# A change to a kernel

A Trainium2 kernel in raw Bass. Each change is traced through the code before it is run; then its result is given, and at the end why.

## The inputs

From the reference program:

~~~python
D_MODEL = 1024
BATCH = 1
SEQ = 512
DEPTH = 1
DEC_BATCH = 8
DEC_SEQ = 1
PAST_LEN = 4096
PAGE_SIZE = 128
A_HEADS = 8
A_HEAD_DIM = 64
A_WIDTH = A_HEADS * A_HEAD_DIM
DECAY_RANK = 64
ICLR_RANK = 64
GATE_RANK = 128
GN_EPS = 64e-5
B_HEADS = 8
B_HEAD_DIM = 64
B_WIDTH = B_HEADS * B_HEAD_DIM
Q_BLOCK = 128
SHIFT_COLS = 3 * A_WIDTH + DECAY_RANK + ICLR_RANK + GATE_RANK
FOX_COLS = 3 * B_WIDTH + B_HEADS
GATE_COLS = 2 * D_MODEL
IN_COLS = SHIFT_COLS + FOX_COLS + GATE_COLS
A_SPLITS = [A_WIDTH, 2 * A_WIDTH, 3 * A_WIDTH, 3 * A_WIDTH + DECAY_RANK, 3 * A_WIDTH + DECAY_RANK + ICLR_RANK]
PEER_HEADS = 8
PEER_N_KEYS = 128
PEER_N_EXPERTS = PEER_N_KEYS * PEER_N_KEYS
PEER_TOPK = 16
PEER_QDIM = 256
PEER_HALF = PEER_QDIM // 2
PEER_BLOCK = 128
DN_ALPHA = (2.0 * DEPTH) ** 0.25
DN_BETA = (8.0 * DEPTH) ** -0.25
LN_EPS = 1e-5
kernel_name = 'rwkv7_fox_peer_hybrid_step'
~~~

The reference program's inputs, by name, type and shape:

~~~text
x_prompt: float32 [1, 512, 1024]
x_sample: float32 [8, 1, 1024]
cache_k: float32 [1, 320, 128, 8, 64]
cache_v: float32 [1, 320, 128, 8, 64]
cache_logf: float32 [1, 320, 128, 8]
state_wkv: float32 [1, 8, 8, 64, 64]
state_shift: float32 [1, 8, 1792]
page_table: int32 [8, 32]
c_prompt: float32 [1, 1024]
c_sample: float32 [8, 1024]
w_ada: float32 [1, 1024, 6144]
b_ada: float32 [1, 6144]
w_in: float32 [1, 1024, 5384]
mu_shift: float32 [1, 1792]
w0: float32 [1, 512]
w2_decay: float32 [1, 64, 512]
a0: float32 [1, 512]
a2_iclr: float32 [1, 64, 512]
g2_gate: float32 [1, 128, 512]
k_k: float32 [1, 512]
k_a: float32 [1, 512]
r_k: float32 [1, 8, 64]
ln_x_w: float32 [1, 512]
ln_x_b: float32 [1, 512]
b_forget: float32 [1, 8]
w_up_a: float32 [1, 512, 1024]
w_up_b: float32 [1, 512, 1024]
w_o: float32 [1, 1024, 1024]
ln1_g: float32 [1, 1024]
ln1_b: float32 [1, 1024]
peer_wq: float32 [1, 1024, 2048]
peer_keys1: float32 [1, 128, 128]
peer_keys2: float32 [1, 128, 128]
peer_u: float32 [1, 16384, 1024]
peer_v: float32 [1, 16384, 1024]
ln2_g: float32 [1, 1024]
ln2_b: float32 [1, 1024]
~~~

## The kernel

This version passes the check below. Parts that the changes do not touch are left out, as marked.

~~~python
from contextlib import ExitStack
import numpy as np
import concourse.bass as bass
from concourse import mybir
P = 128
D = 1024
KD = D // P
T = 512
NT = T // P
NS = 8
TT = T + NS
H = 8
HD = 64
W = H * HD
NC = W // P
SHIFT = 3 * W + 64 + 64 + 128
MS = SHIFT // P
QCOL, KCOL, VCOL, FCOL = SHIFT, SHIFT + W, SHIFT + 2 * W, SHIFT + 3 * W
GCOL = FCOL + H
IN_COLS = GCOL + 2 * D
PAGES = 32
PAGE = 128
POOL = 320
RING = 8
C = 64
NCH = T // C
NG = NCH // 2
LEVELS = 6
PH = 8
KEYS = 128
TOP = 16
SLOTS = PH * TOP
ALPHA = 2.0 ** 0.25
LN_EPS = 1e-5
GN_EPS = 64e-5
DECAY = float(np.exp(-0.5))
SCALE = HD ** -0.5
NEG = -1.0e30
LOW = -3.0e38
CONST = {}
# ... lines 41 to 46 left out
CONST_COLS = _at
CONST_B = CONST["causal"][0]
CONST_C = CONST["headones"][0]
PAR = {}
# ... lines 51 to 55 left out
PAR_ROWS = _at
def constants():
    c = np.zeros((P, CONST_COLS), np.float32)
    p = np.arange(P)
    def put(name, value):
        at, n = CONST[name]
        c[:value.shape[0], at:at + n] = value
# ... lines 63 to 75 left out
    rows = np.zeros((NS + 1, NS + 1, P))
    for n in range(NS + 1):
        rows[n, n] = 1.0
# ... lines 79 to 81 left out
    return c
(LOAD, PROJ, SAMPLE, FOX, PRE, STATE, CHAIN, MIX, OUT, QUERY, PEER) = range(11)
def place_buffers(buffers, limit):
    placed = {}
    for name, n, a, b in sorted(buffers, key=lambda x: -(x[1] + 3200 * (x[3] - x[2]))):
        at, moved = 0, True
        while moved:
            moved = False
            for o, (oat, on, oa, ob) in placed.items():
                if not (b < oa or ob < a) and at < oat + on and oat < at + n:
                    at, moved = oat + on, True
        placed[name] = (at, n, a, b)
        assert at + n <= limit, (name, at + n, limit)
    return placed
BUFFERS = [
    ("const", CONST_B, LOAD, PEER), ("const_b", CONST_C - CONST_B, LOAD, FOX),
    ("const_c", CONST_COLS - CONST_C, PRE, MIX), ("par", PAR_ROWS + 24, LOAD, MIX), ("c_t", KD * 9, LOAD, OUT),
    ("stats", 16, LOAD, PEER), ("eps", 2, LOAD, PEER),
    ("x_rows", NT * D, LOAD, LOAD), ("xs_rows", D, LOAD, LOAD), ("c_rows", 2 * D, LOAD, LOAD),
    ("par_rows", P, LOAD, LOAD), ("shift_rows", SHIFT, LOAD, LOAD), ("shift_t", MS * NS, LOAD, PROJ),
    ("logf_rows", 2 * D, LOAD, LOAD), ("prefix", 2 * D, LOAD, LOAD), ("page_tot", 64, LOAD, LOAD),
    ("ada_t", 16 * 9, LOAD, PROJ), ("ada_rows", 2 * 512, LOAD, LOAD), ("h_t", KD * TT, LOAD, MIX), ("w_f", KD * H, LOAD, PROJ),
    ("wring0", 4096, LOAD, QUERY), ("wring1", 4096, LOAD, QUERY),
    ("mix", MS * TT, PROJ, MIX), ("prev", MS * TT, PROJ, PROJ), ("z9", MS * 9, PROJ, PROJ),
    ("shift_out", 512, PROJ, SAMPLE),
# ... lines 107 to 118 left out
    ("so_rows", W, STATE, MIX), ("vm", 2 * W, CHAIN, CHAIN),
    ("g", 2 * H * P, CHAIN, CHAIN), ("bkn", 2 * NC * P, CHAIN, CHAIN), ("uv", 3 * W, CHAIN, CHAIN),
    ("inv", 2 * NC * C, CHAIN, CHAIN), ("inv_t", 2 * NC * C, CHAIN, CHAIN), ("y", 2 * NC * C, CHAIN, CHAIN),
    ("xt", 2 * NC * C, CHAIN, CHAIN), ("r_sb", NC * C, CHAIN, CHAIN), ("state", NC * C, CHAIN, CHAIN),
    ("o_t", NC * TT, CHAIN, MIX),
    ("n1", NC * TT, MIX, MIX), ("n2", NC * TT, MIX, MIX), ("mixed", KD * TT, MIX, OUT), ("sg", 2 * TT, MIX, MIX),
    ("sgs", KD * NS, MIX, MIX),
    ("x2", NT * D, OUT, OUT), ("xs2", D, OUT, OUT), ("an", 4 * D, OUT, OUT), ("bc", 4 * D, OUT, PEER),
    ("lng", 4 * D, OUT, PEER), ("x1", 5 * D, OUT, PEER), ("h2", 5 * D, OUT, PEER), ("g2s", D, OUT, PEER),
    ("h2_t", KD * TT, OUT, QUERY), ("key_t", 2 * P, OUT, PEER), ("key_rows", 2 * P, OUT, OUT),
    ("qp", 16 * TT, QUERY, PEER), ("ta", 2048, QUERY, PEER), ("tb", 2048, QUERY, PEER),
    ("idx", 5 * SLOTS, QUERY, PEER), ("coef", 5 * SLOTS, QUERY, PEER), ("top", 1552, QUERY, PEER),
    ("rows", RING * D, PEER, PEER), ("diag", RING * P, PEER, PEER), ("stage", 4 * RING, PEER, PEER),
    ("ids_row", NS * PAGES, LOAD, CHAIN), ("ids_col", 2, LOAD, LOAD), ("svalue", 32, STATE, STATE),
    ("so_col", 32, STATE, STATE), ("idx_f", SLOTS, QUERY, PEER), ("idx_s", NS, PEER, PEER),
    ("coef_s", NS * NS, PEER, PEER), ("zero", P, PEER, PEER), ("gelu", 288, PEER, PEER),
]
def psum_jobs():
    jobs = []
    def ring(*names):
        jobs.extend((n, None) for n in names)
    def fixed(bank, name):
        jobs.append((name, bank))
# ... lines 142 to 156 left out
    fixed(7, "lora_s")
    fixed(6, "iclr_s")
    ring(*[f"{x}{c}" for x in ("dec", "iclr", "gate") for c in range(NC)])
    ring(*[f"norm{c}" for c in range(NC)], "norm_s", *[f"bonus{c}" for c in range(NC)], "bonus_s")
    ring(*[f"svec{i}" for i in range(6)], "so")
    for gp in range(NG):
        for n in (2 * gp, 2 * gp + 1):
            ring(f"bk{n}", f"gm{n}_0", f"gm{n}_1")
        for m in (range(0, 3) if gp == 0 else range(2 * gp + 1, 2 * gp + 3)):
            ring(f"vw{m}")
# ... lines 167 to 174 left out
    ring("state", f"vt{NG - 1}")
    ring(*[f"mean{c}" for c in range(NC)], "mean_s", *[f"var{c}" for c in range(NC)], "var_s")
    for br in "AB":
        fixed(6, f"gs{br}")
        fixed(7, f"us{br}")
        ring(*[f"{x}{br}{m}" for m in range(KD) for x in ("g", "u")])
    ring("keys", *[f"{x}{j}" for j in range(8) for x in ("an", "ab")])
    ring(*[f"wo{u}_{t}" for u in range(2) for t in range(NT + 1)])
    ring(*[f"h2{t}_{u}" for t in range(NT) for u in range(2)], "h2s")
    fixed(7, "pqs")
    for m in range(16):
        ring(f"pq{m}")
        if m in (4, 8, 12, 15):
            ring(f"s0_{(m - 1) // 4}")
# ... lines 189 to 197 left out
    for name, bank in jobs:
# ... lines 199 to 203 left out
def hybrid_step(nc, x_prompt, x_sample, cache_k, cache_v, cache_logf, state_wkv, state_shift, page_table,
                c_prompt, c_sample, w_ada, b_ada, w_in, mu_shift, w0, w2_decay, a0, a2_iclr, g2_gate,
                k_k, k_a, r_k, ln_x_w, ln_x_b, b_forget, w_up_a, w_up_b, w_o, ln1_g, ln1_b,
                peer_wq, peer_keys1, peer_keys2, peer_u, peer_v, ln2_g, ln2_b, consts, scratch, scratch_o,
                y_prompt, y_sample, new_k_prompt, new_v_prompt, new_logf_prompt, new_wkv_prompt, new_shift_prompt,
                new_k_sample, new_v_sample, new_logf_sample, new_wkv_sample, new_shift_sample):
    F32 = mybir.dt.float32
    I32 = mybir.dt.int32
    U32 = mybir.dt.uint32
    ALU = mybir.AluOpType
    ACT = mybir.ActivationFunctionType
    AX = mybir.AxisListType
    OFF = bass.IndirectOffsetOnAxis
    ds = bass.ds
    JOB = psum_jobs()
    limit = (nc.sbuf_usable_end - nc.sbuf_base - 64) // 4
    PLACE = place_buffers(BUFFERS, limit)
    ctx = ExitStack()
    with ctx:
        ctx.enter_context(nc.allow_non_contiguous_dma(reason="a page's index a partition"))
        arena = ctx.enter_context(nc.sbuf_tensor("arena", [P, limit], F32))
        bank_of = [ctx.enter_context(nc.psum_tensor(f"bank{i}", [P, 512], F32)) for i in range(8)]
        def sem(name):
            return ctx.enter_context(nc.semaphore(name))
        def buf(name):
            at, n, _, _ = PLACE[name]
            return arena[:, at:at + n]
        def const(name):
            at, n = CONST[name]
            part, base = ("const", 0) if at < CONST_B else ("const_b", CONST_B) if at < CONST_C else ("const_c", CONST_C)
            return buf(part)[:, at - base:at - base + n]
        ident, ones, iota = const("ident"), const("ones"), const("iota")
        rows = const("rows").rearrange("p (n q) -> p n q", n=NS + 1)
        eye = const("eye").rearrange("p (b t) -> p b t", b=NS)
        stats = buf("stats")
        par = buf("par")[:, 0:PAR_ROWS]
        par_more = buf("par")[:, PAR_ROWS:PAR_ROWS + 24]
        one_minus_mu, one_minus_ka = par_more[:, 0:MS], par_more[:, MS:MS + NC]
        def param(name, a=0, b=None):
            at, n = PAR[name]
            return par[:, at + a:at + (n if b is None else b)]
        def blocks(name, n):
            return buf(name).rearrange("p (n x) -> p n x", n=n)
        h_t = blocks("h_t", KD)
        c_t = blocks("c_t", KD)
# ... lines 249 to 258 left out
        def sm(a, b):
            return buf("small")[:, a:b]
# ... lines 261 to 273 left out
        an, bc, lng = buf("an"), blocks("bc", 4), blocks("lng", 4)
# ... lines 275 to 282 left out
        phase_end = sem("phase_end")
# ... lines 284 to 306 left out
        so_in = sem("so_in")
        wkv_stored = sem("wkv_stored")
        an_in = sem("an_in")
        key_in = sem("key_in")
        x2_in = sem("x2_in")
        lng_in = sem("lng_in")
        y_ready = sem("y_ready")
# ... lines 314 to 350 left out
        OUTPUTS = [0]
        TURN = {-1: 0}
# ... lines 353 to 355 left out
        wada = w_ada.rearrange("l (k p) n -> (l p) k n", p=P)
        win = w_in.rearrange("l (k p) n -> (l p) k n", p=P)
        WEIGHTS = [(f"ada{j}", [(wada[:, :, 512 * j:512 * (j + 1)], 0, 512)]) for j in range(4)]
        WEIGHTS += [("q", [(win[:, :, QCOL:QCOL + W], 0, 512)]), ("k", [(win[:, :, KCOL:KCOL + W], 0, 512)]),
                    ("v", [(win[:, :, VCOL:VCOL + W], 0, 512)])]
        WEIGHTS += [(f"z{j}", [(win[:, :, 512 * j:min(512 * (j + 1), SHIFT)], 0, min(512, SHIFT - 512 * j))])
                    for j in range(4)]
        for br, up in (("A", w_up_a), ("B", w_up_b)):
            wup = up.rearrange("l (k p) n -> (l p) k n", p=P)
            g0 = GCOL + (D if br == "B" else 0)
            WEIGHTS += [(f"{br}{j}", [(win[:, :, g0 + 256 * j:g0 + 256 * (j + 1)], 0, 256),
                                      (wup[:, :, 256 * j:256 * (j + 1)], 2048, 256)]) for j in range(4)]
        WEIGHTS += [(f"an{j}", [(wada[:, :, 2 * D + 512 * j:2 * D + 512 * (j + 1)], 0, 512)]) for j in range(8)]
        wov = w_o.rearrange("l (k p) n -> (l p) k n", p=P)
        WEIGHTS += [(f"wo{j}", [(wov[:, :, 512 * j:512 * (j + 1)], 0, 512)]) for j in range(2)]
        wqv = peer_wq.rearrange("l (k p) n -> (l p) k n", p=P)
        WEIGHTS += [(f"wq{j}", [(wqv[:, :, 512 * j:512 * (j + 1)], 0, 512)]) for j in range(4)]
        WJOB = {name: i for i, (name, _) in enumerate(WEIGHTS)}
        def arrivals(i):
            return 16 * sum(len(parts) for j, (_, parts) in enumerate(WEIGHTS[:i + 1]) if j % 2 == i % 2)
        def slot(i, at, k, n):
            return wring[i % 2][:, at:at + k * n].rearrange("p (k n) -> p k n", k=k)
        def full(e, job):
            bank, n = JOB[job]
            e.wait_ge(bank_full[bank], n + 1)
        def read(e, job):
            bank, n = JOB[job]
            e.wait_ge(bank_free[bank], n + 1)
        def bank(job):
            return bank_of[JOB[job][0]]
        def make_link(e, step):
            count = [0]
            def link(ins, job=None, signal=None, at=None):
                if job is not None:
                    ins.then_inc(bank_free[JOB[job][0]], 1)
                    e.wait_ge(bank_free[JOB[job][0]], JOB[job][1] + 1)
                elif signal is not None:
                    ins.then_inc(signal, 1)
                    e.wait_ge(signal, at)
                else:
                    count[0] += 1
                    ins.then_inc(step, 1)
                    e.wait_ge(step, count[0])
            def in_loop(i, turns, per):
                first, k = count[0], [0]
                count[0] += turns * per
                def link_in_loop(ins, wait=True):
                    k[0] += 1
                    assert k[0] <= per
                    ins.then_inc(step, 1)
                    if wait:
                        e.wait_ge(step, i * per + (first + k[0]))
                return link_in_loop
            link.in_loop = in_loop
            return link
        def end_phase(e, phase):
            e.drain().then_inc(phase_end, 1)
            e.wait_ge(phase_end, 3 * (phase + 1))
        def col(name, n, i=0):
            return buf(name)[:, i:i + n]
# ... lines 416 to 422 left out
        def _(sp):
            def load(dst, src, signal):
                sp.dma_start(dst, src).then_inc(signal, 16)
            def store(dst, src):
                sp.dma_start(dst, src).then_inc(stored, 16)
                OUTPUTS[0] += 16
            def weights(*names):
                for name in names:
                    i = WJOB[name]
                    if i >= 2:
                        full(sp, last_use[WEIGHTS[i - 2][0]])
                    for src, at, n in WEIGHTS[i][1]:
                        load(slot(i, at, src.shape[1], n), src, w_in_slot[i % 2])
# ... lines 436 to 451 left out
            load(buf("bf")[0:8, 0:1], b_forget.rearrange("l h -> h l"), forget_in)
            load(buf("bf")[0:8, 8:16], b_forget.to_broadcast([8, H]), forget_in)
            load(buf("w_f").rearrange("p (k n) -> p k n", k=KD), win[:, :, FCOL:FCOL + H], wf_in)
            load(buf("lora")[0:64, 0:512], w2_decay.rearrange("l r n -> (l r) n"), lora_in)
            load(buf("lora")[64:128, 0:512], a2_iclr.rearrange("l r n -> (l r) n"), lora_in)
            load(buf("lora")[:, 512:1024], g2_gate.rearrange("l r n -> (l r) n"), lora_in)
            weights("ada2", "ada3", "q", "k", "v", "z0", "z1", "z2", "z3", "A0", "A1")
            for u in range(4):
                read(sp, f"shift{u}")
                n = min(4, MS - 4 * u) * P
                store(new_shift_sample.rearrange("l b n -> (l b) n")[:, 512 * u:512 * u + n], buf("shift_out")[0:8, 0:n])
                store(new_shift_prompt.rearrange("l b n -> (l b) n")[:, 512 * u:512 * u + n], buf("shift_out")[8:9, 0:n])
                sp.wait_ge(stored, OUTPUTS[0])
                sp.sem_inc(shift_stored, 1)
            nk = new_k_prompt.rearrange("l o (t p) h d -> p (l o t) (h d)", p=P)
            nv = new_v_prompt.rearrange("l o (t p) h d -> p (l o t) (h d)", p=P)
            for t in range(NT):
                read(sp, f"krows{t}")
                store(nk[:, t, :], buf("k_rows"))
                sp.wait_ge(stored, OUTPUTS[0])
                sp.sem_inc(krows_out, 1)
            store(nv, v_rows)
# ... lines 474 to 478 left out
            store(new_logf_sample.rearrange("l b o h -> (l b o) h"), f[0:8, T:TT])
            sp.wait_ge(stored, OUTPUTS[0])
            sp.sem_inc(proj_stored, 1)
            sp.wait_ge(phase_end, 3 * (FOX + 1))
            load(buf("const_c"), consts[:, CONST_C:CONST_COLS], masks_in)
            sp.wait_ge(phase_end, 3 * (PRE + 1))
            load(buf("wkv"), state_wkv.rearrange("l b h (e i) j -> (l b h e) (i j)", e=2), state_in)
            for i in range(6):
                read(sp, f"svec{i}")
            load(scratch.rearrange("k b w -> b k w"), buf("snat")[0:8, :].rearrange("b (k w) -> b k w", k=6), heads_out)
            sp.wait_ge(heads_out, 16)
            heads = scratch.rearrange("k b (h n) -> (b h) k n", h=H)
            for e in range(2):
                load(buf("shead")[e:P:2, :].rearrange("p (k n) -> p k n", k=6), heads, heads_in)
            load(buf("svalue"), scratch[4, :, :].rearrange("b (h e n) -> (b h e) n", h=H, e=2), heads_in)
            sp.wait_ge(wkv_ready, 1)
            store(new_wkv_sample.rearrange("l b h (e i) j -> (l b h e) (i j)", e=2), buf("wkv"))
            sp.wait_ge(wkv_ready, 2)
            load(scratch_o.rearrange("b (h e n) -> (b h e) n", h=H, e=2), buf("so_col"), heads_out)
            sp.wait_ge(heads_out, 32)
            load(buf("so_rows")[0:8, :], scratch_o, so_in)
            sp.wait_ge(stored, OUTPUTS[0])
            sp.sem_inc(wkv_stored, 1)
            read(sp, "state")
            store(new_wkv_prompt.rearrange("l o h i j -> i (l o h) j"),
                  buf("y")[0:64, 0:512].rearrange("i (h j) -> i h j", h=H))
            sp.wait_ge(stored, OUTPUTS[0])
            sp.sem_inc(wkv_stored, 1)
            weights("A2", "A3", "B0", "B1", "B2", "B3", "an0", "an1")
            sp.wait_ge(phase_end, 3 * (MIX + 1))
            load(buf("an")[0:9, :], b_ada[:, 2 * D:6 * D].to_broadcast([9, 4 * D]), an_in)
            load(buf("key_rows")[:, 0:P], peer_keys1.rearrange("l n c -> (l n) c"), key_in)
            load(buf("key_rows")[:, P:2 * P], peer_keys2.rearrange("l n c -> (l n) c"), key_in)
            load(buf("x2").rearrange("p (t d) -> p t d", t=NT), x_prompt.rearrange("o (t p) d -> p (o t) d", p=P), x2_in)
            load(buf("xs2")[0:8, :], x_sample.rearrange("b o d -> b (o d)"), x2_in)
            for i, src in enumerate((ln1_g, ln1_b, ln2_g, ln2_b)):
                load(lng[:, i, :], src.to_broadcast([P, D]), lng_in)
            weights(*[f"an{j}" for j in range(2, 8)], "wo0", "wo1", "wq0", "wq1", "wq2", "wq3")
            for t in range(NT + 1):
                sp.wait_ge(y_ready, t + 1)
                if t < NT:
                    store(y_prompt.rearrange("o (t p) d -> p (o t) d", p=P)[:, t, :], h2[:, t, :])
                else:
                    store(y_sample.rearrange("b o d -> b (o d)"), h2[0:8, NT, :])
            sp.wait_ge(stored, OUTPUTS[0])
        @block.gpsimd
        def _(pool):
            pool.wait_ge(ids_in, 32)
            pages_logf = cache_logf.rearrange("l n s h -> (l n) (s h)")
            for t in range(2):
                nc.gpsimd.indirect_dma_start(buf("logf_rows")[:, t * D:(t + 1) * D], None, pages_logf[:, :],
                                             OFF(ap=buf("ids_col")[:, t:t + 1].bitcast(U32), axis=0)).then_inc(logf_in, 16)
            pool.wait_ge(phase_end, 3 * (LOAD + 1))
            ids = buf("ids_row")[0:1, :].bitcast(I32)
            for past, cache in enumerate((cache_k, cache_v)):
# ... lines 534 to 544 left out
            stage = buf("stage").bitcast(U32)
            pool.wait_ge(phase_end, 3 * (QUERY + 1))
            staged = [0]
            def experts(first, passes):
# ... lines 549 to 571 left out
            for kind in range(2):
                use = TURN[NT] + kind
                for b in range(NS):
                    pool.wait_ge(row_free[b], use + 2)
                    nc.gpsimd.indirect_dma_start(gathered[:, b, :], None, tables[kind][:, :],
                                                 OFF(ap=idx_s[:, b:b + 1], axis=0)).then_inc(row_in[b], 16)
        @block.tensor
        def _(pe):
            mm = nc.tensor.matmul
            def begin(job):
                b, n = JOB[job]
                if n:
                    pe.wait_ge(bank_free[b], n)
                return bank_of[b]
            def end(ins, job):
                ins.then_inc(bank_full[JOB[job][0]], 1)
            def weight(name, k, n, at=0):
                i = WJOB[name]
                pe.wait_ge(w_in_slot[i % 2], arrivals(i))
                return slot(i, at, k, n)
            def product(out, pairs, **more):
                for i, (a, b) in enumerate(pairs):
                    ins = mm(out, a, b, start=i == 0, stop=i == len(pairs) - 1, **more)
                return ins
            def turn(out, in_):
                n = in_.shape[0]
                at = in_.start_partition if isinstance(in_.start_partition, int) else in_.start_partition()
                return nc.tensor.transpose(out, in_, ident[at:at + n, at:at + n])
# ... lines 600 to 606 left out
            def turn_ada(j):
                read(pe, f"ada{j}")
                o = begin(f"adat{j}")
                for m in range(4):
                    ins = turn(o[:, 9 * m:9 * m + 9], buf("ada_rows")[0:9, 512 * (j % 2) + P * m:512 * (j % 2) + P * (m + 1)])
                end(ins, f"adat{j}")
# ... lines 613 to 651 left out
            def rows_s(job, w):
                end(product(begin(job)[0:8, 0:w.shape[2]], [(hs[k], w[:, k, :]) for k in range(KD)]), job)
            def columns(job, w, m):
                end(product(begin(job)[:, :], [(w[:, k, P * m:P * (m + 1)], hp[k]) for k in range(KD)]), job)
# ... lines 656 to 756 left out
            def head_sums(name, src):
                for c in range(NC):
                    end(mm(begin(f"{name}{c}")[:, :], const("headones"), src[:, c, 0:T], start=True, stop=True), f"{name}{c}")
                end(mm(begin(f"{name}_s")[:, 0:NC * NS], const("headones"), src[:, :, T:TT], start=True, stop=True), f"{name}_s")
            pe.wait_ge(squares_ready, 1)
            head_sums("norm", t1)
            pe.wait_ge(rk_product, 1)
            head_sums("bonus", buf("bk")[:, 0:NC * TT].rearrange("p (c t) -> p c t", c=NC))
            end_phase(pe, PRE)
            for i in range(6):
                o = begin(f"svec{i}")
# ... lines 768 to 777 left out
            def channels(gp):
                o = begin(f"vt{gp}")
                for n in (2 * gp, 2 * gp + 1):
                    read(pe, f"vo{n}")
                    for c in range(NC):
                        at = 2 * ((n % 2) * NC + c)
                        ins = mm(o[:, at:at + 2], buf("vm")[0:8, W * (n % 2) + P * c:W * (n % 2) + P * (c + 1)],
                                 ident[0:8, 2 * c:2 * c + 2], start=True, stop=True)
                end(ins, f"vt{gp}")
# ... lines 787 to 824 left out
                def small(job, lhs, rhs):
                    o = begin(job)
                    for q, a in pairs:
                        ins = mm(o[a:a + C, C * q:C * (q + 1)], lhs[a:a + C, q, :], rhs[a:a + C, q, :],
                                 start=True, stop=True)
                    end(ins, job)
# ... lines 831 to 897 left out
            pe.wait_ge(key_in, 32)
            o = begin("keys")
            for i in range(2):
                ins = turn(o[:, P * i:P * (i + 1)], buf("key_rows")[:, P * i:P * (i + 1)])
            end(ins, "keys")
            for j in range(8):
                w = weight(f"an{j}", KD, 512)
                end(product(begin(f"an{j}")[0:9, :], [(c_t[:, k, :], w[:, k, :]) for k in range(KD)]), f"an{j}")
                read(pe, f"an{j}")
                end(mm(begin(f"ab{j}")[:, :], rows[0:9, NS, :], an[0:9, 512 * j:512 * (j + 1)], start=True, stop=True),
                    f"ab{j}")
            for u in range(2):
                w = weight(f"wo{u}", KD, 512)
                for t in range(NT + 1):
                    a, n = (P * t, P) if t < NT else (T, NS)
                    end(product(begin(f"wo{u}_{t}")[0:n, :], [(mixed[:, k, a:a + n], w[:, k, :]) for k in range(KD)]),
                        f"wo{u}_{t}")
            for t in range(NT):
# ... lines 916 to 927 left out
            def key_scores(t, groups=range(4)):
                a, n = (P * t, P) if t < NT else (T, NS)
                for gg in groups:
                    o = begin(f"s{t}_{gg}")
                    for i in range(4):
                        m = 4 * gg + i
                        ins = mm(o[0:n, P * i:P * (i + 1)], qp[:, m, a:a + n], key_t[:, m % 2, :], start=True, stop=True)
                    end(ins, f"s{t}_{gg}")
# ... lines 936 to 986 left out
        def _(act):
            link = make_link(act, scalar_step)
            fn = nc.scalar.activation
            def take(job, out, src, func=ACT.Copy, last=True, **more):
                full(act, job)
                link(fn(out, src, func, **more), job=job if last else None)
# ... lines 993 to 1081 left out
                take(f"iclr{c}", iclr[:, c, 0:T], bank(f"iclr{c}")[:, :], ACT.Sigmoid, bias=param("a0", c, c + 1))
            for c in range(NC):
                take(f"gate{c}", gate[:, c, 0:T], bank(f"gate{c}")[:, :])
            act.wait_ge(norm_ready, 1)
            link(fn(buf("t1"), buf("t1"), ACT.Sqrt), signal=pre_acts, at=1)
            act.wait_ge(logs_ready, 1)
            link(fn(buf("sig"), buf("sig"), ACT.Exp, scale=-DECAY), signal=pre_acts, at=2)
            act.wait_ge(logs_ready, 2)
            link(fn(buf("sig"), buf("iclr"), ACT.Exp, scale=-DECAY))
            link(fn(buf("iclr"), buf("iclr"), ACT.Exp, scale=DECAY), signal=pre_acts, at=3)
            end_phase(act, PRE)
            for i in range(6):
                take(f"svec{i}", buf("snat")[0:8, W * i:W * (i + 1)], bank(f"svec{i}")[0:8, :])
            end_phase(act, STATE)
            take("so", o_t[:, :, T:TT], bank("so")[:, 0:NC * NS].rearrange("p (c b) -> p c b", c=NC))
            def channels(gp):
                o = bank(f"vt{gp}")[:, 0:4 * NC].rearrange("p (b c e) -> p e c b", b=2, e=2)
                for e in range(2):
                    part = slice(C * e, C * (e + 1))
                    take(f"vt{gp}", b_out[part, :, T + 2 * gp:T + 2 * gp + 2], o[part, e, :, :], last=e == 1)
# ... lines 1102 to 1133 left out
            for i, br in enumerate("AB"):
# ... lines 1135 to 1142 left out
                take(f"gs{br}", sgs, bank(f"gs{br}")[:, 0:KD * NS], ACT.Sigmoid)
            end_phase(act, MIX)
            take("keys", buf("key_t"), bank("keys")[:, 0:2 * P])
            for j in range(8):
                take(f"ab{j}", bc[:, j // 2, 512 * (j % 2):512 * (j % 2 + 1)], bank(f"ab{j}")[:, :])
            def root(n, count):
                act.wait_ge(var_ready, count)
                link(fn(stats[0:n, 14:15], stats[0:n, 13:14], ACT.Sqrt, bias=eps[0:n, 0:1]), signal=root_ready, at=count)
# ... lines 1151 to 1158 left out
            def key_scores(t, groups=range(4)):
                n = P if t < NT else NS
                if t >= 2:
                    act.wait_ge(top_done, t - 1)
                for gg in groups:
                    take(f"s{t}_{gg}", buf("ta" if t % 2 == 0 else "tb")[0:n, 512 * gg:512 * (gg + 1)],
                         bank(f"s{t}_{gg}")[0:n, :])
            def gate_exp(t):
                n = P if t < NT else NS
                act.wait_ge(gate_ready, t + 1)
                link(fn(coef[0:n, t, :], coef[0:n, t, :], ACT.Exp), signal=gate_exps, at=t + 1)
            def gelu_exp(t):
                act.wait_ge(gelu_arg, t + 1)
                link(fn(gelu[:, 0:SLOTS], gelu[:, 0:SLOTS], ACT.Tanh, scale=0.7978845608028654), signal=gelu_tanh, at=t + 1)
# ... lines 1173 to 1205 left out
        def _(dve):
# ... lines 1207 to 1209 left out
            MUL, ADD, SUB, MAX, MIN = ALU.mult, ALU.add, ALU.subtract, ALU.max, ALU.min
            def along(x, shape, *axes):
                for a in axes:
                    x = x.unsqueeze(a)
                return x.to_broadcast(shape)
# ... lines 1215 to 1255 left out
                    def page_dot(j):
                        dve.wait_ge(page_loaded[j], b * 64 + gg * 16 + 16)
                        tt(pages[:, j, :], pages[:, j, :], qflat[:, ds(b * W, W)], MUL).then_inc(page_product, 1)
                    def page_sum(j):
                        dve.wait_ge(page_product, b * PAGES + gg * RING + (j + 1))
                        red(scores[:, :, ds(b * PAGES + gg * RING + j, 1)].rearrange("p h o -> p (h o)"),
                            pages[:, j, :].rearrange("p (h d) -> p h d", h=H), AX.X, ADD).then_inc(page_free[j], 1)
# ... lines 1263 to 1312 left out
            NR = NT * H
# ... lines 1314 to 1325 left out
            R, K, V = mix[:, 0:NC, :], mix[:, NC:2 * NC, :], mix[:, 2 * NC:3 * NC, :]
# ... lines 1327 to 1353 left out
            def chunked(x, a=0, b=P):
                return x[a:b, :, 0:T].rearrange("p c (n t) -> p c n t", n=NCH)
# ... lines 1356 to 1376 left out
            S = buf("wkv").rearrange("p (i j) -> p i j", j=HD)
            X = buf("wkv_tmp").rearrange("p (i j) -> p i j", j=HD)
# ... lines 1379 to 1444 left out
                link(ts(n1[:, c, :], n1[:, c, :], param("ln_x_w", c, c + 1), param("ln_x_b", c, c + 1), MUL, ADD))
            link(tt(n1, n1, R, ADD))
            link(tt(o_t, n1, gate, MUL), signal=a_ready, at=1)
            for br in "AB":
                for m in range(KD):
                    read(dve, f"g{br}{m}")
                    full(dve, f"u{br}{m}")
# ... lines 1452 to 1463 left out
                else:
                    link(tt(sgs, sgs, o, MUL))
                    link(tt(mixed[:, :, T:TT], mixed[:, :, T:TT], sgs, ADD), job="usB")
            end_phase(dve, MIX)
            dve.wait_ge(an_in, 16)
            for j in range(8):
                full(dve, f"an{j}")
                part = an[0:9, 512 * j:512 * (j + 1)]
                if j // 2 == 2:
                    link(tt(part, part, bank(f"an{j}")[0:9, :], ADD))
                    link(nc.vector.tensor_scalar_add(part, part, 1.0), job=f"an{j}")
                else:
                    link(tt(part, part, bank(f"an{j}")[0:9, :], ADD), job=f"an{j}")
            link(nc.vector.tensor_copy(buf("g2s")[0:8, :], an[0:8, 3 * D:4 * D]))
            dve.wait_ge(x2_in, 32)
            dve.wait_ge(lng_in, 64)
            norms = [0]
            def layer_norm(x, n, i):
                norms[0] += 1
                for u in range(2):
                    link(nc.vector.bn_stats(stats[0:n, 6 * u:6 * u + 6], x[:, 512 * u:512 * (u + 1)]))
                link(nc.vector.bn_aggr(stats[0:n, 12:14], stats[0:n, 0:12]), signal=var_ready, at=norms[0])
                dve.wait_ge(root_ready, norms[0])
                link(nc.vector.reciprocal(stats[0:n, 15:16], stats[0:n, 14:15]))
                link(ts(x, x, stats[0:n, 12:13], stats[0:n, 15:16], SUB, MUL))
                link(tt(x, x, lng[0:n, i, :], MUL))
                return tt(x, x, lng[0:n, i + 1, :], ADD)
            def mod(i, t, n):
                return bc[:, i, :] if t < NT else an[0:8, i * D:(i + 1) * D]
            read(dve, "ab7")
            for u in range(2):
                for t in range(NT + 1):
                    n = P if t < NT else NS
                    full(dve, f"wo{u}_{t}")
                    part = slice(512 * u, 512 * (u + 1))
                    link(tt(x1[0:n, t, part], bank(f"wo{u}_{t}")[0:n, :], mod(0, t, n)[:, part], MUL), job=f"wo{u}_{t}")
            for t in range(NT + 1):
# ... lines 1501 to 1508 left out
            def field(at, n):
                return top[:, at:at + n]
# ... lines 1511 to 1519 left out
            def top16(link, values, indices, src, spare):
                rows = range(src.shape[1])
                steps = (lambda i: nc.vector.max(values[:, i, 0:8], src[:, i, :]),
                         lambda i: nc.vector.max_index(indices[:, i, 0:8], values[:, i, 0:8], src[:, i, :]),
                         lambda i: nc.vector.match_replace(spare[:, i, :], values[:, i, 0:8], src[:, i, :], LOW),
                         lambda i: nc.vector.max(values[:, i, 8:16], spare[:, i, :]),
                         lambda i: nc.vector.max_index(indices[:, i, 8:16], values[:, i, 8:16], spare[:, i, :]))
                for step in steps:
                    dve.sem_inc(sort_tick, 1)
                    for i in rows:
                        link(step(i), wait=i == rows[-1])
            CHOOSE = 30
            def choose_head(link, t, i, head=0):
# ... lines 1533 to 1552 left out
            def gates(t):
                n = P if t < NT else NS
                gate_t = coef[0:n, t, :].rearrange("p (h k) -> p h k", h=PH)
                link(nc.vector.tensor_copy(smax[0:n], gate_t[:, :, 0]), signal=top_done, at=t + 1)
                link(tt(gate_t, gate_t, along(smax[0:n], [n, PH, TOP], 2), SUB), signal=gate_ready, at=t + 1)
                dve.wait_ge(gate_exps, t + 1)
                link(red(ssum[0:n], gate_t, AX.X, ADD))
                link(nc.vector.reciprocal(ssum[0:n], ssum[0:n]))
                link(tt(gate_t, gate_t, along(ssum[0:n], [n, PH, TOP], 2), MUL),
                     signal=idx_ready if t < NT else top_s_ready, at=t + 1 if t < NT else 1)
# ... lines 1563 to 1572 left out
            def gelu_times_gate(x, y, gate_x, count):
                link(tt(y, x, x, MUL))
                link(ts(y, y, 0.044715, 1.0, MUL, ADD))
                link(tt(y, y, x, MUL), signal=gelu_arg, at=count)
                dve.wait_ge(gelu_tanh, count)
                link(stt(y, y, 1.0, x, ADD, MUL))
                return lambda out: stt(out, y, 0.5, gate_x, MUL, MUL)
            def output(t, n):
                for u in range(2):
                    part = slice(512 * u, 512 * (u + 1))
                    job = f"y{t}_{u}" if t < NT else f"ys_{u}"
                    full(dve, job)
                    g2 = bc[:, 3, part] if t < NT else buf("g2s")[0:8, part]
                    link(tt(h2[0:n, t, part], bank(job)[0:n, :], g2, MUL), job=job)
                link(stt(h2[0:n, t, :], x1[0:n, t, :], ALPHA, h2[0:n, t, :], MUL, ADD))
                link(layer_norm(h2[0:n, t, :], n, 2), signal=y_ready, at=t + 1)
# ... lines 1589 to 1636 left out
INPUTS = ["x_prompt", "x_sample", "cache_k", "cache_v", "cache_logf", "state_wkv", "state_shift", "page_table",
# ... lines 1638 to 1640 left out
OUTPUT_SHAPES = [(1, T, D), (NS, 1, D), (1, 1, T, H, HD), (1, 1, T, H, HD), (1, 1, T, H), (1, 1, H, HD, HD),
                 (1, 1, SHIFT), (1, NS, 1, H, HD), (1, NS, 1, H, HD), (1, NS, 1, H), (1, NS, H, HD, HD), (1, NS, SHIFT)]
def kernel(**inputs):
# ... lines 1644 to 1646 left out
    arrays, args = {}, []
    for name in INPUTS:
        a = np.ascontiguousarray(inputs[name])
        arrays[f"in_{name}"] = a
        args.append(nc.dram_tensor(f"in_{name}", a.shape, mybir.dt.from_np(a.dtype), kind="ExternalInput").ap())
    arrays["in_constants"] = constants()
    args.append(nc.dram_tensor("in_constants", (P, CONST_COLS), mybir.dt.float32, kind="ExternalInput").ap())
    args.append(nc.dram_tensor("scratch_heads", (6, NS, W), mybir.dt.float32, kind="Internal").ap())
    args.append(nc.dram_tensor("scratch_out", (NS, W), mybir.dt.float32, kind="Internal").ap())
    for i, shape in enumerate(OUTPUT_SHAPES):
        args.append(nc.dram_tensor(f"out_{i}", shape, mybir.dt.float32, kind="ExternalOutput").ap())
    hybrid_step(nc, *args)
    r = run_bass_kernel_spmd(nc, [arrays], core_ids=[0])
    return tuple(r.results[0][f"out_{i}"] for i in range(len(OUTPUT_SHAPES)))
~~~

## The check

Each version is built for the chip and then run in the instruction-level simulator with its race detector on. The run must end, and the outputs must be finite and agree with the reference within bounds. A version can fail by a data race, a semaphore race, a deadlock, NaN or inf, wrong values, a read of memory that it has not written, or a refusal by the build. The simulator fills memory that was never written with NaN and refuses most reads of bytes that still belong to an earlier tile.

## Change 1, to the kernel above

~~~diff
--- before.py
+++ after.py
@@ -83,7 +83,7 @@
 (LOAD, PROJ, SAMPLE, FOX, PRE, STATE, CHAIN, MIX, OUT, QUERY, PEER) = range(11)
 def place_buffers(buffers, limit):
     placed = {}
-    for name, n, a, b in sorted(buffers, key=lambda x: -(x[1] + 3200 * (x[3] - x[2]))):
+    for name, n, a, b in sorted(buffers, key=lambda x: -(x[1] + 1200 * (x[3] - x[2]) + 2000 * (x[2] <= PRE <= x[3]))):
         at, moved = 0, True
         while moved:
             moved = False
@@ -95,7 +95,7 @@
     return placed
 BUFFERS = [
     ("const", CONST_B, LOAD, PEER), ("const_b", CONST_C - CONST_B, LOAD, FOX),
-    ("const_c", CONST_COLS - CONST_C, PRE, MIX), ("par", PAR_ROWS + 24, LOAD, MIX), ("c_t", KD * 9, LOAD, OUT),
+    ("const_c", CONST_COLS - CONST_C, PRE, MIX), ("par", PAR_ROWS + 24, LOAD, MIX), ("c_t", KD * 9, LOAD, PRE),
     ("stats", 16, LOAD, PEER), ("eps", 2, LOAD, PEER),
     ("x_rows", NT * D, LOAD, LOAD), ("xs_rows", D, LOAD, LOAD), ("c_rows", 2 * D, LOAD, LOAD),
     ("par_rows", P, LOAD, LOAD), ("shift_rows", SHIFT, LOAD, LOAD), ("shift_t", MS * NS, LOAD, PROJ),
@@ -123,7 +123,8 @@
     ("o_t", NC * TT, CHAIN, MIX),
     ("n1", NC * TT, MIX, MIX), ("n2", NC * TT, MIX, MIX), ("mixed", KD * TT, MIX, OUT), ("sg", 2 * TT, MIX, MIX),
     ("sgs", KD * NS, MIX, MIX),
-    ("x2", NT * D, OUT, OUT), ("xs2", D, OUT, OUT), ("an", 4 * D, OUT, OUT), ("bc", 4 * D, OUT, PEER),
+    ("x2", NT * D, OUT, OUT), ("xs2", D, OUT, OUT), ("an", 4 * D, MIX, OUT), ("bc", 4 * D, MIX, PEER),
+    ("bb", 4 * D, MIX, MIX), ("an_rows", 2 * 512, PRE, PRE),
     ("lng", 4 * D, OUT, PEER), ("x1", 5 * D, OUT, PEER), ("h2", 5 * D, OUT, PEER), ("g2s", D, OUT, PEER),
     ("h2_t", KD * TT, OUT, QUERY), ("key_t", 2 * P, OUT, PEER), ("key_rows", 2 * P, OUT, OUT),
     ("qp", 16 * TT, QUERY, PEER), ("ta", 2048, QUERY, PEER), ("tb", 2048, QUERY, PEER),
@@ -157,7 +158,10 @@
     fixed(7, "lora_s")
     fixed(6, "iclr_s")
     ring(*[f"{x}{c}" for x in ("dec", "iclr", "gate") for c in range(NC)])
-    ring(*[f"norm{c}" for c in range(NC)], "norm_s", *[f"bonus{c}" for c in range(NC)], "bonus_s")
+    ring(*[f"an{j}" for j in range(5)])
+    ring(*[f"norm{c}" for c in range(NC)], "norm_s")
+    ring(*[f"an{j}" for j in range(5, 8)])
+    ring(*[f"bonus{c}" for c in range(NC)], "bonus_s")
     ring(*[f"svec{i}" for i in range(6)], "so")
     for gp in range(NG):
         for n in (2 * gp, 2 * gp + 1):
@@ -178,7 +182,7 @@
         fixed(6, f"gs{br}")
         fixed(7, f"us{br}")
         ring(*[f"{x}{br}{m}" for m in range(KD) for x in ("g", "u")])
-    ring("keys", *[f"{x}{j}" for j in range(8) for x in ("an", "ab")])
+    ring("keys")
     ring(*[f"wo{u}_{t}" for u in range(2) for t in range(NT + 1)])
     ring(*[f"h2{t}_{u}" for t in range(NT) for u in range(2)], "h2s")
     fixed(7, "pqs")
@@ -204,7 +208,7 @@
 def hybrid_step(nc, x_prompt, x_sample, cache_k, cache_v, cache_logf, state_wkv, state_shift, page_table,
                 c_prompt, c_sample, w_ada, b_ada, w_in, mu_shift, w0, w2_decay, a0, a2_iclr, g2_gate,
                 k_k, k_a, r_k, ln_x_w, ln_x_b, b_forget, w_up_a, w_up_b, w_o, ln1_g, ln1_b,
-                peer_wq, peer_keys1, peer_keys2, peer_u, peer_v, ln2_g, ln2_b, consts, scratch, scratch_o,
+                peer_wq, peer_keys1, peer_keys2, peer_u, peer_v, ln2_g, ln2_b, consts, scratch, scratch_o, scratch_m,
                 y_prompt, y_sample, new_k_prompt, new_v_prompt, new_logf_prompt, new_wkv_prompt, new_shift_prompt,
                 new_k_sample, new_v_sample, new_logf_sample, new_wkv_sample, new_shift_sample):
     F32 = mybir.dt.float32
@@ -307,6 +311,7 @@
         so_in = sem("so_in")
         wkv_stored = sem("wkv_stored")
         an_in = sem("an_in")
+        mod_out = sem("mod_out")
         key_in = sem("key_in")
         x2_in = sem("x2_in")
         lng_in = sem("lng_in")
@@ -360,12 +365,12 @@
                     ("v", [(win[:, :, VCOL:VCOL + W], 0, 512)])]
         WEIGHTS += [(f"z{j}", [(win[:, :, 512 * j:min(512 * (j + 1), SHIFT)], 0, min(512, SHIFT - 512 * j))])
                     for j in range(4)]
+        WEIGHTS += [(f"an{j}", [(wada[:, :, 2 * D + 512 * j:2 * D + 512 * (j + 1)], 0, 512)]) for j in range(8)]
         for br, up in (("A", w_up_a), ("B", w_up_b)):
             wup = up.rearrange("l (k p) n -> (l p) k n", p=P)
             g0 = GCOL + (D if br == "B" else 0)
             WEIGHTS += [(f"{br}{j}", [(win[:, :, g0 + 256 * j:g0 + 256 * (j + 1)], 0, 256),
                                       (wup[:, :, 256 * j:256 * (j + 1)], 2048, 256)]) for j in range(4)]
-        WEIGHTS += [(f"an{j}", [(wada[:, :, 2 * D + 512 * j:2 * D + 512 * (j + 1)], 0, 512)]) for j in range(8)]
         wov = w_o.rearrange("l (k p) n -> (l p) k n", p=P)
         WEIGHTS += [(f"wo{j}", [(wov[:, :, 512 * j:512 * (j + 1)], 0, 512)]) for j in range(2)]
         wqv = peer_wq.rearrange("l (k p) n -> (l p) k n", p=P)
@@ -455,7 +460,7 @@
             load(buf("lora")[0:64, 0:512], w2_decay.rearrange("l r n -> (l r) n"), lora_in)
             load(buf("lora")[64:128, 0:512], a2_iclr.rearrange("l r n -> (l r) n"), lora_in)
             load(buf("lora")[:, 512:1024], g2_gate.rearrange("l r n -> (l r) n"), lora_in)
-            weights("ada2", "ada3", "q", "k", "v", "z0", "z1", "z2", "z3", "A0", "A1")
+            weights("ada2", "ada3", "q", "k", "v", "z0", "z1", "z2", "z3", "an0", "an1")
             for u in range(4):
                 read(sp, f"shift{u}")
                 n = min(4, MS - 4 * u) * P
@@ -481,6 +486,10 @@
             sp.sem_inc(proj_stored, 1)
             sp.wait_ge(phase_end, 3 * (FOX + 1))
             load(buf("const_c"), consts[:, CONST_C:CONST_COLS], masks_in)
+            for j in range(8):
+                read(sp, f"an{j}")
+                load(scratch_m[:, 512 * j:512 * (j + 1)], buf("an_rows")[0:9, 512 * (j % 2):512 * (j % 2 + 1)], mod_out)
+                weights(f"an{j + 2}" if j < 6 else f"A{j - 6}")
             sp.wait_ge(phase_end, 3 * (PRE + 1))
             load(buf("wkv"), state_wkv.rearrange("l b h (e i) j -> (l b h e) (i j)", e=2), state_in)
             for i in range(6):
@@ -504,16 +513,20 @@
                   buf("y")[0:64, 0:512].rearrange("i (h j) -> i h j", h=H))
             sp.wait_ge(stored, OUTPUTS[0])
             sp.sem_inc(wkv_stored, 1)
-            weights("A2", "A3", "B0", "B1", "B2", "B3", "an0", "an1")
+            sp.wait_ge(phase_end, 3 * (CHAIN + 1))
+            sp.wait_ge(mod_out, 8 * 16)
+            load(buf("bb"), b_ada[:, 2 * D:6 * D].to_broadcast([P, 4 * D]), an_in)
+            load(buf("bc"), scratch_m[8:9, :].to_broadcast([P, 4 * D]), an_in)
+            load(buf("an")[0:8, :], scratch_m[0:8, :], an_in)
+            weights("A2", "A3", "B0", "B1", "B2", "B3", "wo0", "wo1")
             sp.wait_ge(phase_end, 3 * (MIX + 1))
-            load(buf("an")[0:9, :], b_ada[:, 2 * D:6 * D].to_broadcast([9, 4 * D]), an_in)
             load(buf("key_rows")[:, 0:P], peer_keys1.rearrange("l n c -> (l n) c"), key_in)
             load(buf("key_rows")[:, P:2 * P], peer_keys2.rearrange("l n c -> (l n) c"), key_in)
             load(buf("x2").rearrange("p (t d) -> p t d", t=NT), x_prompt.rearrange("o (t p) d -> p (o t) d", p=P), x2_in)
             load(buf("xs2")[0:8, :], x_sample.rearrange("b o d -> b (o d)"), x2_in)
             for i, src in enumerate((ln1_g, ln1_b, ln2_g, ln2_b)):
                 load(lng[:, i, :], src.to_broadcast([P, D]), lng_in)
-            weights(*[f"an{j}" for j in range(2, 8)], "wo0", "wo1", "wq0", "wq1", "wq2", "wq3")
+            weights("wq0", "wq1", "wq2", "wq3")
             for t in range(NT + 1):
                 sp.wait_ge(y_ready, t + 1)
                 if t < NT:
@@ -758,8 +771,14 @@
                 for c in range(NC):
                     end(mm(begin(f"{name}{c}")[:, :], const("headones"), src[:, c, 0:T], start=True, stop=True), f"{name}{c}")
                 end(mm(begin(f"{name}_s")[:, 0:NC * NS], const("headones"), src[:, :, T:TT], start=True, stop=True), f"{name}_s")
+            def modulations(js):
+                for j in js:
+                    w = weight(f"an{j}", KD, 512)
+                    end(product(begin(f"an{j}")[0:9, :], [(c_t[:, k, :], w[:, k, :]) for k in range(KD)]), f"an{j}")
+            modulations(range(5))
             pe.wait_ge(squares_ready, 1)
             head_sums("norm", t1)
+            modulations(range(5, 8))
             pe.wait_ge(rk_product, 1)
             head_sums("bonus", buf("bk")[:, 0:NC * TT].rearrange("p (c t) -> p c t", c=NC))
             end_phase(pe, PRE)
@@ -900,12 +919,6 @@
             for i in range(2):
                 ins = turn(o[:, P * i:P * (i + 1)], buf("key_rows")[:, P * i:P * (i + 1)])
             end(ins, "keys")
-            for j in range(8):
-                w = weight(f"an{j}", KD, 512)
-                end(product(begin(f"an{j}")[0:9, :], [(c_t[:, k, :], w[:, k, :]) for k in range(KD)]), f"an{j}")
-                read(pe, f"an{j}")
-                end(mm(begin(f"ab{j}")[:, :], rows[0:9, NS, :], an[0:9, 512 * j:512 * (j + 1)], start=True, stop=True),
-                    f"ab{j}")
             for u in range(2):
                 w = weight(f"wo{u}", KD, 512)
                 for t in range(NT + 1):
@@ -1082,13 +1095,21 @@
                 take(f"iclr{c}", iclr[:, c, 0:T], bank(f"iclr{c}")[:, :], ACT.Sigmoid, bias=param("a0", c, c + 1))
             for c in range(NC):
                 take(f"gate{c}", gate[:, c, 0:T], bank(f"gate{c}")[:, :])
+            def modulations(js):
+                for j in js:
+                    if j >= 2:
+                        act.wait_ge(mod_out, 16 * (j - 1))
+                    take(f"an{j}", buf("an_rows")[0:9, 512 * (j % 2):512 * (j % 2 + 1)], bank(f"an{j}")[0:9, :])
+            modulations(range(5))
             act.wait_ge(norm_ready, 1)
             link(fn(buf("t1"), buf("t1"), ACT.Sqrt), signal=pre_acts, at=1)
+            modulations(range(5, 8))
             act.wait_ge(logs_ready, 1)
             link(fn(buf("sig"), buf("sig"), ACT.Exp, scale=-DECAY), signal=pre_acts, at=2)
             act.wait_ge(logs_ready, 2)
             link(fn(buf("sig"), buf("iclr"), ACT.Exp, scale=-DECAY))
             link(fn(buf("iclr"), buf("iclr"), ACT.Exp, scale=DECAY), signal=pre_acts, at=3)
+            act.wait_ge(mod_out, 8 * 16)
             end_phase(act, PRE)
             for i in range(6):
                 take(f"svec{i}", buf("snat")[0:8, W * i:W * (i + 1)], bank(f"svec{i}")[0:8, :])
@@ -1143,8 +1164,6 @@
                 take(f"gs{br}", sgs, bank(f"gs{br}")[:, 0:KD * NS], ACT.Sigmoid)
             end_phase(act, MIX)
             take("keys", buf("key_t"), bank("keys")[:, 0:2 * P])
-            for j in range(8):
-                take(f"ab{j}", bc[:, j // 2, 512 * (j % 2):512 * (j % 2 + 1)], bank(f"ab{j}")[:, :])
             def root(n, count):
                 act.wait_ge(var_ready, count)
                 link(fn(stats[0:n, 14:15], stats[0:n, 13:14], ACT.Sqrt, bias=eps[0:n, 0:1]), signal=root_ready, at=count)
@@ -1445,6 +1464,11 @@
                 link(ts(n1[:, c, :], n1[:, c, :], param("ln_x_w", c, c + 1), param("ln_x_b", c, c + 1), MUL, ADD))
             link(tt(n1, n1, R, ADD))
             link(tt(o_t, n1, gate, MUL), signal=a_ready, at=1)
+            dve.wait_ge(an_in, 48)
+            for x, n in ((an, NS), (buf("bc"), P)):
+                for i in range(4):
+                    part = slice(i * D, (i + 1) * D)
+                    link(stt(x[0:n, part], x[0:n, part], 1.0 if i == 2 else 0.0, buf("bb")[0:n, part], ADD, ADD))
             for br in "AB":
                 for m in range(KD):
                     read(dve, f"g{br}{m}")
@@ -1465,15 +1489,6 @@
                     link(tt(sgs, sgs, o, MUL))
                     link(tt(mixed[:, :, T:TT], mixed[:, :, T:TT], sgs, ADD), job="usB")
             end_phase(dve, MIX)
-            dve.wait_ge(an_in, 16)
-            for j in range(8):
-                full(dve, f"an{j}")
-                part = an[0:9, 512 * j:512 * (j + 1)]
-                if j // 2 == 2:
-                    link(tt(part, part, bank(f"an{j}")[0:9, :], ADD))
-                    link(nc.vector.tensor_scalar_add(part, part, 1.0), job=f"an{j}")
-                else:
-                    link(tt(part, part, bank(f"an{j}")[0:9, :], ADD), job=f"an{j}")
             link(nc.vector.tensor_copy(buf("g2s")[0:8, :], an[0:8, 3 * D:4 * D]))
             dve.wait_ge(x2_in, 32)
             dve.wait_ge(lng_in, 64)
@@ -1490,7 +1505,6 @@
                 return tt(x, x, lng[0:n, i + 1, :], ADD)
             def mod(i, t, n):
                 return bc[:, i, :] if t < NT else an[0:8, i * D:(i + 1) * D]
-            read(dve, "ab7")
             for u in range(2):
                 for t in range(NT + 1):
                     n = P if t < NT else NS
@@ -1653,6 +1667,7 @@
     args.append(nc.dram_tensor("in_constants", (P, CONST_COLS), mybir.dt.float32, kind="ExternalInput").ap())
     args.append(nc.dram_tensor("scratch_heads", (6, NS, W), mybir.dt.float32, kind="Internal").ap())
     args.append(nc.dram_tensor("scratch_out", (NS, W), mybir.dt.float32, kind="Internal").ap())
+    args.append(nc.dram_tensor("scratch_modulations", (NS + 1, 4 * D), mybir.dt.float32, kind="Internal").ap())
     for i, shape in enumerate(OUTPUT_SHAPES):
         args.append(nc.dram_tensor(f"out_{i}", shape, mybir.dt.float32, kind="ExternalOutput").ap())
     hybrid_step(nc, *args)
~~~

### Trace

1. Hunks in order.
- `place_buffers`: new sort key, so every arena address may move.
- `BUFFERS`: `c_t` ends at PRE; `an` and `bc` start at MIX; new `bb` (4096 floats, MIX) and `an_rows` (1024 floats, PRE).
- `psum_jobs`: `an0..an4` before `norm`, `an5..an7` before `bonus`; `ab*` removed.
- New argument `scratch_m`, DRAM (9, 4096); new semaphore `mod_out`.
- `WEIGHTS`: `an0..7` move ahead of `A*`, `B*`.
- SP: early load of `an0`, `an1`; a loop of eight stores `an_rows` → `scratch_m` on `mod_out`; three loads on `an_in` after CHAIN; `wo0`, `wo1` loaded earlier.
- PE: `modulations` in PRE; the `an`/`ab` block of OUT removed.
- ACT: `modulations` copies the banks into `an_rows`, waits on `mod_out`; `ab` takes removed.
- DVE: bias add in MIX after `an_in >= 48`; old adds and `read(dve, "ab7")` removed.
- `kernel`: declares `scratch_modulations`.

2. Weight ring. Indices: ada 0–3, q 4, k 5, v 6, z 7–10, an 11–18, A 19–22, B 23–26, wo 27–28, wq 29–32. SP issues an0, an1, then in the loop an2..an7, A0, A1, then A2..B3, wo0, wo1, then wq. That is list order, so `arrivals(i)` counts correctly. Slot reuse waits `full(sp, last_use[WEIGHTS[i - 2][0]])`: an2 (13) follows an0 (11), A0 (19) follows an6 (17), wo0 (27) follows B2 (25). `last_use` is defined in lines left out. Eight blocks were inserted, an even number, so A and B keep their slot parity.

3. Do wo0 and wo1, loaded during MIX, clash? `wring0/1` live LOAD..QUERY, and the loads wait for the last use of B2 and B3. PE reads them through `weight(f"wo{u}")`, which waits on `w_in_slot`. That wait closes it.

4. PSUM order. PE issues an0–4, norm, an5–7, bonus, matching the new `ring` lines. Each `an{j}` output is `[0:9, :]`, 512 fp32, one bank, with `start=i == 0`. ACT frees it through `take(..., job)`. The bank assignment is left out.

5. Deadlock? SP reaches the loop after `phase_end >= 3 * (FOX + 1)`. Trip 0: `read(sp, "an0")` needs ACT's copy, which needs PE's an0, whose weight was loaded early. PE an2 needs `weights("an2")` of trip 0; ACT take an2 needs store 0. Trip 3 loads an5; trip 4 needs ACT's an4, taken before `act.wait_ge(norm_ready, 1)`. PE passes an4 and then does norm, so `norm_ready` does not depend on an5. ACT an5 comes after the Sqrt that signals `pre_acts` 1, so DVE can go on to `rk_product`. Trips 6 and 7 load A0, A1 after `full` of an6, an7. ACT's `mod_out >= 128` is met by trip 7, ahead of SP's PRE wait. No cycle appears in the printed lines.

6. `an_rows` halves and `mod_out`. ACT writes half `j % 2`; store j reads it and adds 16 to the single `mod_out`. ACT waits:
- j=2: `mod_out >= 16`, meant as store 0 done;
- j=3: 32, meant as store 1 done;
- j=5: 64; j=7: 96, meant as store 5 done.

Can two stores be in flight together? Trip 0: SP passes `read(sp, "an0")`, issues store 0, then `weights("an2")`, which waits only on PE's use of an0. Trip 1: `read(sp, "an1")` needs ACT's take of an1, and that take has no `mod_out` wait because `j >= 2` is false. SP issues store 1 with no wait on store 0. Both are ordered by nothing and both increment `mod_out`.

7. What meets `wait_ge(mod_out, 16)` at j=2? The Trainium skill, "DMA: Bandwidth & Descriptors", states that completion is not first-in first-out per issuing engine, and that two DMAs in flight on one semaphore can fill the count before the earlier one has landed. So store 1 can supply the 16 meant for store 0. The same page gives the split: slowest dim 9 on both sides gives k = 9, and the sequencer writes the other 7 at once; two issued stores post 14 before any data moves, and two engine completions of either reach 16. The wait is met by different increments.

8. Later trips. Store 2 is issued only after ACT passed the wait of 16. At j=3 the value 32 can be made by stores 0 and 2, or 1 and 2, with the remaining one still open. At j=7, stores 5 and 6 are unordered in the same way. The consequence is a write of ACT into `an_rows[0:9, 0:512]` while store 0 may still read it. That overwrite comes after the wait in ACT's stream, and the ambiguity exists already when store 1 is issued. The printed lines of other rings avoid this: weights use `w_in_slot[i % 2]`, pages `page_loaded[j]`, and `stored` is waited at its full total `OUTPUTS[0]`.

9. The waits of 128. `act.wait_ge(mod_out, 8 * 16)` and `sp.wait_ge(mod_out, 8 * 16)` ask for the full total, which only all eight stores give. They protect the reuse of `an_rows` after PRE and the reads of `scratch_m`. All 9 × 4096 elements are written by the eight stores before those reads.

10. `bb`, `bc`, `an`. They start at MIX and are loaded after `phase_end >= 3 * (CHAIN + 1)`. The store of `new_wkv_prompt` from `y`, which may share their bytes, is finished by `sp.wait_ge(stored, OUTPUTS[0])` just above. DVE waits for 48, three loads of 16, the full count. Its operands are all SBUF from partition 0. Only rows 0:8 of `an` are loaded, and `x[0:n]` with `n = NS`, `an[0:8]` in `mod` and the `g2s` copy stay inside them.

11. Values. The old code added bias and product, plus 1.0 where `j // 2 == 2`, columns 2048:3072, and broadcast row 8 by `rows[0:9, NS, :]`. The new code adds `1.0 if i == 2` on columns `2D:3D` and broadcasts `scratch_m[8:9]`. The same numbers result. The removed `read(dve, "ab7")` guarded ACT's writes of `bc`; the writers are now the DMA and DVE itself, covered by `an_in` and `link`. `an` is last read in OUT as before.

12. Space and `c_t`. MIX gains 3 × 4096 floats, 48 KiB a partition, and PRE 4 KiB. Part of `BUFFERS` is left out, so the total against `assert at + n <= limit` cannot be formed. The only printed read of `c_t` now lies before `end_phase(pe, PRE)`, inside its shortened life.

13. Weighing. Weight order, PSUM order, values and the full-total waits close. Space stays open, and a failed assert would come first, but no printed line shows it. The fault shown by the code is `act.wait_ge(mod_out, 16 * (j - 1))` with stores 0 and 1 unordered on one semaphore; that lack of order holds on every schedule. The overwrite of `an_rows` is second, since it follows the wait. The version is expected to fail by a semaphore race on `mod_out`, at the value 16.

Verdict before the run: it fails with a semaphore race (chance of passing: 14 in 100).

### Result

The version failed with a semaphore race.

~~~text
SemaphoreRace: Activation (I-7378) waits for semaphore $179 mod_out >= 16, which can be met by SP (I-147) (incremented it to 16) and also by SP (I-151) (incremented it to 32): on hardware the wait may pass after either.
~~~

## Trying a fix

Steps 6 and 7 found this fault: Activation's wait for `mod_out >= 16` at j=2 can be met by either unordered SP store, I-147 or I-151. Each half of `an_rows` needs its own semaphore and count, which lets stores of different halves remain in flight together.

~~~diff
--- before.py
+++ after.py
@@ -312,5 +312,5 @@
         wkv_stored = sem("wkv_stored")
         an_in = sem("an_in")
-        mod_out = sem("mod_out")
+        mod_out = [sem(f"mod_out{i}") for i in range(2)]
         key_in = sem("key_in")
         x2_in = sem("x2_in")
@@ -489,5 +489,5 @@
             for j in range(8):
                 read(sp, f"an{j}")
-                load(scratch_m[:, 512 * j:512 * (j + 1)], buf("an_rows")[0:9, 512 * (j % 2):512 * (j % 2 + 1)], mod_out)
+                load(scratch_m[:, 512 * j:512 * (j + 1)], buf("an_rows")[0:9, 512 * (j % 2):512 * (j % 2 + 1)], mod_out[j % 2])
                 weights(f"an{j + 2}" if j < 6 else f"A{j - 6}")
             sp.wait_ge(phase_end, 3 * (PRE + 1))
@@ -515,5 +515,6 @@
             sp.sem_inc(wkv_stored, 1)
             sp.wait_ge(phase_end, 3 * (CHAIN + 1))
-            sp.wait_ge(mod_out, 8 * 16)
+            sp.wait_ge(mod_out[0], 4 * 16)
+            sp.wait_ge(mod_out[1], 4 * 16)
             load(buf("bb"), b_ada[:, 2 * D:6 * D].to_broadcast([P, 4 * D]), an_in)
             load(buf("bc"), scratch_m[8:9, :].to_broadcast([P, 4 * D]), an_in)
@@ -1099,5 +1100,5 @@
                 for j in js:
                     if j >= 2:
-                        act.wait_ge(mod_out, 16 * (j - 1))
+                        act.wait_ge(mod_out[j % 2], 16 * (j // 2))
                     take(f"an{j}", buf("an_rows")[0:9, 512 * (j % 2):512 * (j % 2 + 1)], bank(f"an{j}")[0:9, :])
             modulations(range(5))
@@ -1110,5 +1111,6 @@
             link(fn(buf("sig"), buf("iclr"), ACT.Exp, scale=-DECAY))
             link(fn(buf("iclr"), buf("iclr"), ACT.Exp, scale=DECAY), signal=pre_acts, at=3)
-            act.wait_ge(mod_out, 8 * 16)
+            act.wait_ge(mod_out[0], 4 * 16)
+            act.wait_ge(mod_out[1], 4 * 16)
             end_phase(act, PRE)
             for i in range(6):
~~~

Before take j, Activation waits for all `j // 2` earlier stores of the same half. Store j follows that take through `read(sp, f"an{j}")`, so its increment comes after the wait and cannot fill it. Four stores per half give the final count of 64. One more semaphore is used. The remaining risk is a second fault in the moved buffers or in left-out lines, hidden by the first stop; the printed lines show none. Chance of passing: 85 in 100.

The patched version passed the check.

The run confirms that the race on `mod_out` is gone and that no second fault stood behind it in this check; the patched version was not run on a chip. The patch cures the fault and adds no order beyond the intended one: a store of each half may still be in flight together. It costs one more semaphore and gives up no part of the change. The printed lines show no other place to mend.

## Why change 1 failed

The rule is in the Trainium skill, "DMA: Bandwidth & Descriptors": two DMAs in flight on one semaphore can fill the count of a wait below their full total before the earlier one has landed; the page advises one semaphore for each in-flight slot. Before the change the products went from PSUM into `an` under the bank semaphores, and no DMA stored them from a staging buffer.

No overwrite on a chip is shown (not run). The take of `an2` also follows the full arrival of the 128-partition load `weights("an2")`, which SP issues after store 0 and which runs on all 16 engines, store 0's among them. Within one queue of one engine, a later packet's write comes after an earlier packet's read, so store 0 has read its half by then. The waits for 128 cover the write of store 0 into `scratch_m`. The race is that the wait for 16 does not itself show that store 0 is done.

The trace in hindsight. Steps 6 and 7 decided it, and they hold. "The same numbers result" in step 11 holds only up to rounding: where 1.0 is added, the old code added it after the bias and the new code adds it before.

Step 8 went too far in "while store 0 may still read it": it passed over the load of weight `an2`, issued after store 0 and complete before the take. In the patched version the wait on the half's own semaphore rules that overwrite out without leaning on the load.

Steps 2, 4, 5 and 6 rested on left-out lines (`last_use`, the bank assignment, the DVE lines behind `norm_ready`), as did "`an` is last read in OUT" in step 11. The result settles the space doubt of step 12: the kernel built and ran.

To carry over. When several DMAs increment one semaphore, check every wait below its full total: list the increments that the wait does not count, and confirm that each is ordered after the wait or after the increments that it counts. A semaphore for each buffer slot is one way to get this.
